# A change to a kernel

A Trainium2 kernel in raw Bass. Each change is traced through the code before it is run; then its result is given, and at the end why.

## The inputs

From the reference program:

~~~python
D_MODEL = 1024
BATCH = 1
SEQ = 512
DEPTH = 2
CHUNK = 64
Q_BLOCK = 128
N_MIXERS = 2
DIFF_HEADS = 8
DIFF_HEAD_DIM = D_MODEL // (2 * DIFF_HEADS)
SB_HEADS = 16
SB_HEAD_DIM = D_MODEL // SB_HEADS
N_GROUPS = 4
EXPERTS_PER_GROUP = 8
N_EXPERTS = N_GROUPS * EXPERTS_PER_GROUP
TOP_K = 2
EXPERT_HIDDEN = D_MODEL // 2
MOE_BLOCK = 128
RMS_EPS = 1e-6
SUBLN_EPS = 1e-5
MEM_LEN = 256
EPS = 1e-6
GLA_HEADS = 4
GLA_DV = 96
GLA_DK = 48
GLA_QK = GLA_HEADS * GLA_DK
GLA_WIDTH = GLA_HEADS * GLA_DV
GLA_GATE_RANK = 16
GLA_TAU = 16.0
GLA_CHUNK = 64
CONV_WIDTH = 256
CONV_K = 3
MLA_HEADS = 6
MLA_NOPE = 64
MLA_ROPE = 32
MLA_V = 64
MLA_Q_RANK = 256
MLA_KV_RANK = 256
MLA_WIDTH = MLA_HEADS * MLA_V
ROPE_BASE = 10000.0
D_MIX = GLA_WIDTH + CONV_WIDTH + MLA_WIDTH
MEM_HEADS = 4
MEM_HEAD_DIM = 128
MEM_INNER = MEM_HEADS * MEM_HEAD_DIM
IN_WIDTH = sum(IN_SPLITS)
_drawn_inputs = setup_inputs
def setup_inputs(seed=0):
    out = dict(first_inputs(seed))
    for name, value in second_inputs(seed + 1).items():
        if name != "x":
            out[name + "_2"] = value
    return out
def setup_inputs(seed=0):
    import zlib
    import numpy as np
    out = dict(_drawn_inputs(seed))
    spreads = {}
    factors = {'norm1_g': 3.373,
     'diff_lambda_k1': 8.0,
     'diff_lambda_q2': 8.0,
     'diff_subln_g': 3.934,
     'router_group_b': 5.185,
     'router_expert_b': 3.932,
     'gla_b_gate_2': 8.0,
     'gla_norm_2': 5.772,
     'mla_q_norm_2': 8.0,
     'mla_kv_norm_2': 8.0,
     'norm_xattn_2': 8.0,
     'norm_mem_2': 8.0,
     'norm_final_2': 2.826}
    for name, (base, spread) in spreads.items():
        noise = np.random.default_rng([zlib.crc32(name.encode()), seed]).standard_normal(out[name].shape)
        drawn = base * np.exp(spread * noise) if base else spread * noise
        out[name] = __import__('jax').numpy.asarray(drawn.astype(out[name].dtype))
    for name, factor in factors.items():
        out[name] = (out[name] * factor).astype(out[name].dtype)
    return out
~~~

## The kernel

This version passes the check below. Parts that the changes do not touch are left out, as marked.

~~~python
import math
from contextlib import ExitStack
import numpy as np
import concourse.bass as bass
from concourse import mybir
F32 = mybir.dt.float32
F32R = mybir.dt.float32r
I32 = mybir.dt.int32
ALU = mybir.AluOpType
ACT = mybir.ActivationFunctionType
AX = mybir.AxisListType.X
P = 128
D = 1024
S = 512
T = S // P
KD = D // P
DEPTH = 2
BANK = 512
BANKS = 8
SLOTS = 4
SLOT = 4096
# ... lines 22 to 26 left out
HD = 64
GROUPS = 4
PER_GROUP = 8
EXPERTS = GROUPS * PER_GROUP
HIDDEN = 512
KH = HIDDEN // P
ROWS = 64
MORE_BLOCKS = 2 * S // ROWS
MAX_BLOCKS = EXPERTS + MORE_BLOCKS
MIN_PAIRS = EXPERTS // 2
MAX_PAIRS = MAX_BLOCKS // 2
TABLE = MAX_BLOCKS + 4
MEM = 256
MT = MEM // P
GH, GDK, GDV, CHUNK = 4, 48, 96, 64
GQK, GV = GH * GDK, GH * GDV
CW = 256
MH, NOPE, ROPE, MV = 6, 64, 32, 64
MQ = NOPE + ROPE
RANK = 256
XH, XD = 4, 128
# ... lines 48 to 88 left out
    at, n = {}, 0
    for name, a in parts.items():
        at[name] = (n, a.shape[1])
# ... lines 92 to 96 left out
        self.kind, self.arg, self.fill, self.load, self.turn, self.residual = kind, arg, fill, load, turn, residual
        self.scaled, self.grouped, self.tiles_before = scaled, grouped, tiles_before
        self.updates = updates
def attention_steps(heads, ahead, per_head):
    steps = heads * T
    order = [(what, 0) for what in per_head]
# ... lines 103 to 113 left out
    order = []
# ... lines 115 to 123 left out
    at, fills = 0, {}
# ... lines 125 to 142 left out
def gla_fill(stage, what, h, part=0):
# ... lines 144 to 154 left out
AHEAD = 2
UNSCALED = ("mix", "xattn")
MOD_CHUNKS = 4
MOD_GROUPS = DEPTH * 6 * D // (MOD_CHUNKS * BANK)
MOD_EVERY = 6
MOD_FROM = 4
# ... lines 161 to 166 stand in the diff
        kinds += [("mod", layer), ("norm", ("first1", layer)), ("qkv", layer),
# ... lines 168 to 173 left out
    for layer in range(DEPTH):
# ... lines 175 to 178 left out
    kinds += [("final", 1)]
    fills = {
        "mod": 1, "norm": KD, "qkv": 24, "diff": len(diff_fills()), "stick": 0, "otrans": KD,
# ... lines 182 to 188 stand in the diff
        "qkv": [T * j + T - 1 for j in range(3 * D // BANK)],
        "project": [project_fills()["chunk", j, T - 1] for j in range(len(IN_CHUNKS))], "latent_up": [2 * T - 1, 4 * T - 1],
        "mix_out": [6, 7], "xq": [XH - 1], "x_out": [7],
    }
    plan, last_reader, fill, seen, residual, updates, scaled, grouped, tiles = [], [], 0, {}, None, 0, 0, 0, 0
    for kind, arg in kinds:
        plan.append(Stage(kind, arg, fill, len(last_reader), seen.get(kind, 0), residual,
                          scaled, grouped, tiles, updates))
# ... lines 197 to 203 stand in the diff
        if kind == "memory":
            tiles += MT
        seen[kind] = seen.get(kind, 0) + 1
        if (kind, arg) == ("mod", 1):
            continue
        for r in readers.get(kind, []):
# ... lines 210 to 216 stand in the diff
    return plan, last_reader
def build_program(nc, x, c, norm1_g, norm2_g, ada_w, ada_b, diff_w_in, diff_w_out,
# ... lines 219 to 226 left out
    plan, last_reader = plan_stages()
    ctx = ExitStack()
    with ctx:
        def sbuf(name, shape, dtype=F32):
            return ctx.enter_context(nc.sbuf_tensor(name, shape, dtype))
        def semaphore(name):
            return ctx.enter_context(nc.semaphore(name))
# ... lines 234 to 237 left out
        XN, XN_R = twofold("normed_by_token", [P, T, D])
        HT, HT_R = twofold("normed_by_feature", [P, KD, S])
        BIGA, BIGA_R = twofold("projections", [P, T * 3136])
        RING, RING_R = twofold("weight_ring", [P, SLOTS, SLOT])
        X = sbuf("residual", [P, T, D])
        GB = sbuf("gates", [P, 2, D])
        SCR, SCR_R = twofold("scratch", [P, 6144])
# ... lines 245 to 247 left out
        PS = ctx.enter_context(nc.psum_tensor("banks", [P, BANKS, BANK], F32))
# ... lines 249 to 255 left out
        ident = const("ident")
        ones = const("ones")
        SUMSQ = sbuf("sum_of_squares", [P, 32])
        RSTD = sbuf("reciprocal_rms", [P, 32])
# ... lines 260 to 270 left out
        WTS = sbuf("expert_weights", [P, 2, T])
        TABI = sbuf("slot_table", [P, 2, TABLE], I32)
        CTRL = sbuf("block_experts", [1, MAX_BLOCKS + 8], I32)
# ... lines 274 to 284 left out
        at = table_at["alibi"][0]
# ... lines 286 to 288 left out
        mod_d = nc.dram_tensor("modulation", [DEPTH, 6 * D], F32, kind="Internal").ap()
        y_d = nc.dram_tensor("y_rows", [2 * S, D], F32, kind="Internal").ap()
# ... lines 291 to 298 left out
        def full_wait(eng, n):
            eng.wait_ge(bank_full[n % BANKS], n // BANKS + 1)
        def drained_wait(eng, n):
            eng.wait_ge(bank_drained[n % BANKS], n // BANKS + 1)
        def free_wait(eng, n):
            if n >= BANKS:
                eng.wait_ge(bank_drained[n % BANKS], n // BANKS)
        def loaded_wait(eng, u):
            eng.wait_ge(slot_loaded[u % SLOTS], 16 * (u // SLOTS + 1))
        def bank(n):
            return PS[:, n % BANKS, :]
        def slot(u, width, k=KD):
            return RING[:, u % SLOTS, 0:k * width].rearrange("p (k n) -> p k n", k=k)
        def residual_wait(eng, stage, t=None):
            if stage.residual is None:
# ... lines 314 to 320 stand in the diff
                    drained_wait(eng, n + 2 * tile)
                    drained_wait(eng, n + 2 * tile + 1)
        residual_written = semaphore("residual_written")
        act_prepared = semaphore("act_prepared")
        dve_prepared = semaphore("dve_prepared")
        sumsq_ready = semaphore("sumsq_ready")
        rstd_ready = semaphore("rstd_ready")
        xn_ready = semaphore("xn_ready")
# ... lines 329 to 332 left out
        mod_columns_in = semaphore("mod_columns_in")
        mod_gates_in = semaphore("mod_gates_in")
# ... lines 335 to 363 left out
        experts_over = semaphore("experts_over")
        expert_banks_over = semaphore("expert_banks_over")
# ... lines 366 to 372 stand in the diff
        mixer_up = semaphore("mixer_up")
# ... lines 374 to 387 left out
        PARTS = 6
# ... lines 389 to 414 left out
        YB = SCR[:, 1536:2048]
        GE = SCR[:, 2048:2304]
        GR = SCR[:, 2304:2560]
        Y2 = [XN, HT.rearrange("p (t a) n -> p t (a n)", t=T)]
# ... lines 419 to 427 left out
        MEM_W = [BIGA[:, SLOT * n:SLOT * (n + 1)].rearrange("p (k n) -> p k n", k=KD) for n in range(2)]
        MEMT = BIGA[:, 8192:10240].rearrange("p (t n) -> p t n", t=MT)
        MEM_OUT = BIGA[:, 8192:10240]
        MEM_K = MEM_OUT[:, 0:XH * MEM].rearrange("p (h s) -> p h s", h=XH)
        MEM_V = MEM_OUT[:, XH * MEM:].rearrange("p (t n) -> p t n", t=MT)
        MEMHT = BIGA[:, 10240:12288].rearrange("p (k s) -> p k s", k=KD)
# ... lines 434 to 490 left out
        ROUTE = {}
        at = 0
        for name, dims in (("logits", (T, 36)), ("gmax", (T,)), ("gshift", (T, 4)), ("gexp", (T, 4)), ("gsum", (T,)),
# ... lines 494 to 498 left out
                           ("count", (32,)), ("nblocks", (32,)), ("upto", (32,)), ("first", (32,)), ("over", (T, 32)),
# ... lines 500 to 506 stand in the diff
                v = v.rearrange("p (a b) -> p a b", a=dims[0])
            if len(dims) == 3:
# ... lines 509 to 515 stand in the diff
        HALF_ROWS = [slice(HD * m, HD * m + OUTS) for m in range(2)]
        def gains(stage):
            which, layer = stage.arg
# ... lines 519 to 523 left out
        def lane_columns(stage, k):
            if stage.arg[0] == "first2":
                h, j = divmod(k, KD // 2)
                return slice(BANK * h + j, BANK * (h + 1), KD // 2)
            return slice(k, D, KD)
# ... lines 529 to 533 left out
        def group_stored(eng, g):
            eng.wait_ge(mod_stored[g % 2], 16 * (g // 2 + 1))
# ... lines 536 to 585 left out
        def unit_width(stage, i):
            return BANK
        def rounded_slot(u, width):
            return RING_R[:, (u % SLOTS) * SLOT:(u % SLOTS) * SLOT + KD * width].rearrange("p (k n) -> p k n", k=KD)
# ... lines 590 to 595 stand in the diff
        @block.sync
        def _(sp):
# ... lines 598 to 606 left out
            def load_early(stage, units):
                for i in units:
                    width, k, src = whole_loads(stage)[i]
                    u = stage.load + 2 * i
                    full_wait(sp, last_reader[u - SLOTS])
                    sp.dma_start(slot(u, width, k), src).then_inc(slot_loaded[u % SLOTS], 16)
                    loaded_early.add(u)
            for stage in plan:
                layer = stage.arg
                def modulation_columns(layer, quarters):
                    for q, part in quarters:
                        columns, row = MODC[:, q, :], mod_d[layer, part * D:(part + 1) * D]
                        if q < 2:
                            sp.dma_start(columns, row.rearrange("(p k) -> p k", p=P)).then_inc(mod_columns_in, 16)
# ... lines 621 to 634 stand in the diff
                    residual_wait(sp, stage)
                    modulation_gates(1)
                if stage.kind == "attn_out":
                    if layer:
                        drained_wait(sp, plan[[p.kind for p in plan].index("route")].fill)
                    by_lane = RW.rearrange("p (h k) n -> p h k n", h=2)
                    with nc.allow_non_contiguous_dma(reason="narrow router weights"):
                        for h in range(2):
                            rows = slice(BANK * h, BANK * (h + 1))
                            sp.dma_start(by_lane[:, h, :, 0:GROUPS], router_group_w[layer][rows].rearrange("(p k) n -> p k n", p=P)).then_inc(router_in, 16)
                            sp.dma_start(by_lane[:, h, :, GROUPS:], router_expert_w[layer][rows].rearrange("(p k) n -> p k n", p=P)).then_inc(router_in, 16)
                    sp.dma_start(RB[:, 0:GROUPS], router_group_b[layer].partition_broadcast(P)).then_inc(router_in, 16)
# ... lines 647 to 653 stand in the diff
                    if stage.arg == 1:
                        for t in range(T):
                            sp.wait_ge(residual_written, stage.updates + t + 1)
                            sp.dma_start(out[0].rearrange("(t p) n -> p t n", p=P)[:, t, :], X[:, t, :]).then_inc(stored, 16)
# ... lines 658 to 709 left out
                if stage.kind == "experts":
# ... lines 711 to 720 left out
                    for n in range(2 * PARTS):
# ... lines 722 to 724 left out
                        if n == 2 * SLOTS:
                            normed = stage_of("norm", ("first2", layer))
                            for t in range(T):
                                sp.wait_ge(xn_ready, normed.tiles_before + t + 1)
                                sp.dma_start(xn_d[t * P:(t + 1) * P, :], XN[:, t, :]).then_inc(xn_stored, 16)
                            full_wait(sp, stage_of("route", layer).fill)
                            drained_wait(sp, stage_of("route", layer).fill)
                        if n == 2 * SLOTS + 2:
                            sp.wait_ge(xn_stored, 16 * T * (layer + 1))
                        sp.dma_start(part_at(n, 4 if n % PARTS < 4 else 2), expert_parts(n // PARTS)[n % PARTS]).then_inc(s.loaded[n], 16)
                    sp.wait_ge(blocks_ready, layer + 1)
                    later_pairs = sp.value_load(CTRL[0:1, MAX_BLOCKS + 1:MAX_BLOCKS + 2], min_val=MIN_PAIRS - 1, max_val=MAX_PAIRS - 1)
                    with sp.Fori(0, later_pairs) as b:
                        for i in range(2):
                            e = sp.value_load(CTRL[0:1, bass.ds(2 * b + (i + 3), 1)], min_val=0, max_val=EXPERTS - 1)
# ... lines 740 to 746 stand in the diff
                last.then_inc(bank_full[n % BANKS], 1)
            pe.wait_ge(inputs_in, 16 * N_FIRST)
            for stage in plan:
# ... lines 750 to 762 left out
                def logit_products(route, m):
                    n = route.fill
                    if m == 0:
                        free_wait(pe, n)
                        pe.wait_ge(router_in, 96 * (route.arg + 1))
                    for k in (2 * m, 2 * m + 1):
                        drained_wait(pe, n - KD + k)
                    for k in (2 * m, 2 * m + 1):
                        last = pe.matmul(bank(n)[HALF_ROWS[k % 2], :], RW[:, k, :], HT[:, k, :], start=m == 0, stop=m == KD // 2 - 1, skip_group_check=True)
# ... lines 772 to 777 stand in the diff
                            pe.wait_ge(dve_prepared, 1)
                            mod_bias(plan[0].fill, 0)
# ... lines 780 to 783 left out
                        free_wait(pe, n)
                        for t in range(tiles):
                            if k == 0 and stage.arg[0] in UNSCALED:
                                residual_wait(pe, stage, t)
                            elif k == 0:
                                pe.wait_ge(xn_ready, stage.tiles_before + t + 1)
# ... lines 790 to 797 stand in the diff
                    return rounded_slot(u0 + 2 * i + 1, unit_width(stage, i)), rounded_slot(u0 + 2 * i, unit_width(stage, i))
# ... lines 799 to 801 left out
                def split_fill(n, out_ap, left, right):
                    free_wait(pe, n)
# ... lines 804 to 822 left out
                if stage.kind == "xq":
                    w = slot(u0, BANK)
                    loaded_wait(pe, u0)
                    for j in range(XH):
                        n = f0 + j
                        free_wait(pe, n)
                        for k in range(KD):
                            if j == 0:
                                drained_wait(pe, f0 - KD + k)
# ... lines 832 to 849 stand in the diff
                        fill_done(last, n)
                if stage.kind == "diff":
# ... lines 852 to 854 left out
                    for what, s in diff_order():
# ... lines 856 to 870 left out
                        rows = slice(i * P, (i + 1) * P)
# ... lines 872 to 957 left out
                if stage.kind == "route":
# ... lines 959 to 976 left out
                    for m in range(KD // 2):
                        n = f0 + 3 + m
                        free_wait(pe, n)
                        for k in (2 * m, 2 * m + 1):
                            for t in range(MT):
                                at = MEM * (k % 2) + t * P
# ... lines 983 to 990 left out
                if stage.kind == "experts":
# ... lines 992 to 998 left out
                    pe.wait_ge(blocks_ready, layer + 1)
# ... lines 1000 to 1006 stand in the diff
                                h = n % 2
                                w = PART_AT[PARTS * i + n].rearrange("p (k n) -> p k n", k=4)
                                pe.wait_ge(s.loaded[PARTS * i + n], 16 * b + 16)
# ... lines 1010 to 1022 left out
                            pe.wait_ge(s.y_out, 2 * b + (i + 1))
                            for h in range(2):
                                w = PART_AT[PARTS * i + 4 + h].rearrange("p (k n) -> p k n", k=2)
                                pe.wait_ge(s.loaded[PARTS * i + 4 + h], 16 * b + 16)
                                for j in range(2):
                                    for half in range(2):
# ... lines 1029 to 1034 stand in the diff
                    def rank_turns(n):
                        free_wait(pe, n)
# ... lines 1037 to 1203 left out
        def _(act):
            own = [0]
            def settle(instruction):
                own[0] += 1
                instruction.then_inc(act_done, 1)
                act.wait_ge(act_done, own[0])
            def drained(instruction, n):
                instruction.then_inc(bank_drained[n % BANKS], 1)
# ... lines 1212 to 1220 left out
            def unit_high(stage, i):
                if i == stage.units:
                    return
                u, width = stage.load + 2 * i, unit_width(stage, i)
                loaded_wait(act, u)
                if u + 1 >= SLOTS:
                    full_wait(act, last_reader[u + 1 - SLOTS])
                act.copy(rounded_slot(u + 1, width), slot(u, width)).then_inc(slot_loaded[(u + 1) % SLOTS], 16)
# ... lines 1229 to 1246 left out
            for stage in plan:
# ... lines 1248 to 1251 left out
                def squares(stage):
# ... lines 1253 to 1266 stand in the diff
                    act.wait_ge(memory_in, 48 * (layer + 1))
                    for t in range(MT):
                        last = act.activation(MEMHT[:, 4 * t:4 * t + 4, :].rearrange("p k s -> p (k s)"), MEMT[:, t, :], ACT.Square,
                                              accum_out=SUMSQ[:, MEM_AT + t:MEM_AT + t + 1])
                    last.then_inc(sumsq_ready, 1)
                if stage.kind == "final" or stage.kind == "norm" and stage.arg[0] not in UNSCALED:
                    squares(stage)
                if stage.kind == "final" and layer == 0:
# ... lines 1275 to 1281 stand in the diff
                    if stage.arg == ("first1", 0):
# ... lines 1283 to 1399 left out
                if stage.kind == "experts":
                    s = blocks[layer]
# ... lines 1402 to 1430 stand in the diff
                        for n in [made["chunk", m, t] for m in chunks for t in range(T)] + [made[what] for what in also]:
# ... lines 1432 to 1538 left out
        def _(pool):
            own = [0]
            def settle(instruction):
                own[0] += 1
                instruction.then_inc(pool_done, 1)
                pool.wait_ge(pool_done, own[0])
            def rstd(n, width, eps, ready, at=0):
                settle(pool.tensor_scalar(RSTD[:, at:at + n], SUMSQ[:, at:at + n], 1.0 / width, eps, ALU.mult, ALU.add))
                pool.tensor_tensor(RSTD[:, at:at + n], RSTD[:, at:at + n], const("minus_half")[:, 0:n], ALU.pow).then_inc(ready, 1)
            def store_group(g):
                layer, cols = mod_group(g)
                pool.dma_start(mod_d[layer, cols].rearrange("(j n) -> j n", j=MOD_CHUNKS), MOD_ROW[g % 2][0:P:32, :]).then_inc(mod_stored[g % 2], 16)
            pool.wait_ge(inputs_in, 16 * N_FIRST)
            for stage in plan:
                layer = stage.arg
# ... lines 1554 to 1560 stand in the diff
                        own[0] += 1
                        pool.wait_ge(pool_done, own[0])
                        pool.tensor_scalar(QUERY_SCALE, RSTD[:, 0:T], XD ** -0.5, None, ALU.mult).then_inc(rstd_ready, 1)
                    else:
                        rstd(T if stage.kind == "final" else gains(stage)[1], D, 1e-6, rstd_ready)
                if stage.kind == "norm" and stage.arg == ("first1", 0):
                    drained_wait(pool, plan[0].fill)
# ... lines 1568 to 1638 left out
        def _(dve):
            own = [0]
            def settle(instruction):
                own[0] += 1
                instruction.then_inc(dve_done, 1)
                dve.wait_ge(dve_done, own[0])
            def drained(instruction, n):
                instruction.then_inc(bank_drained[n % BANKS], 1)
            def unit_low_half(stage, i):
                if i == stage.units:
                    return
                u, width = stage.load + 2 * i, unit_width(stage, i)
                loaded_wait(dve, u + 1)
                dve.tensor_tensor(rounded_slot(u, width), slot(u, width), rounded_slot(u + 1, width).bitcast(F32), ALU.subtract).then_inc(unit_low, 1)
# ... lines 1653 to 1665 left out
            settle(dve.tensor_tensor(CCOL[:, 2, :], CCOL[:, 3, :], CCOL[:, 0, :], ALU.mult))
# ... lines 1667 to 1672 stand in the diff
                if stage.kind == "mod" and layer == 1:
# ... lines 1674 to 1687 stand in the diff
                    product = product_after(stage)
# ... lines 1689 to 1695 stand in the diff
                        shift_and_gain(0, 0).then_inc(dve_prepared, 1)
                        dve.wait_ge(dve_prepared, 2)
                    for k in range(1, KD, 2):
# ... lines 1699 to 1703 left out
                        else:
                            drained(dve.tensor_scalar(dst, src_ap, gain[:, k:k + 1], shift[:, k:k + 1], ALU.mult, ALU.add), n)
# ... lines 1706 to 1712 stand in the diff
                        dve.scalar_tensor_tensor(X[:, t, :], X[:, t, :], RSTD[:, t:t + 1], GB[:, 0, :], ALU.mult, ALU.mult).then_inc(residual_written, 1)
                if stage.kind == "qkv" and layer == 0:
# ... lines 1715 to 1800 left out
                if stage.kind in ("otrans", "mtrans", "xtrans"):
                    order = turn_order(stage)
                    for i in range(1, len(order), 2):
# ... lines 1804 to 1809 left out
                        if product_after(stage):
                            chunk_low_half(product_after(stage), order[i - 1], i - 1)
                            chunk_low_half(product_after(stage), c, i)
                    if stage.kind == "otrans":
# ... lines 1814 to 1820 stand in the diff
                            cols = slice(half * BANK, (half + 1) * BANK)
                            full_wait(dve, n)
                            if stage.kind == "attn_out":
                                gated_y = SCR[:, 5120 + half * BANK:5120 + (half + 1) * BANK]
# ... lines 1825 to 1835 stand in the diff
                        return v.to_broadcast([P, T, n])
# ... lines 1837 to 1843 left out
                    drained(dve.tensor_copy(RT("by_feature")[HALF_ROWS[1], :], bank(f0)[HALF_ROWS[1], :]), f0)
# ... lines 1845 to 1928 left out
                if stage.kind == "experts":
# ... lines 1930 to 1934 left out
                    n_pairs = dve.value_load(CTRL[0:1, 0:1], min_val=MIN_PAIRS, max_val=MAX_PAIRS)
# ... lines 1936 to 1939 left out
                    with dve.Fori(0, n_pairs) as b:
                        for i in range(2):
# ... lines 1942 to 1946 left out
                            dve.tensor_tensor(GR, GR, PS[:, 1, 0:HIDDEN // 2], ALU.mult).then_inc(s.silu_steps, 1)
                            dve.wait_ge(s.silu_steps, 6 * b + (3 * i + 3))
                            dve.wait_ge(s.used, 2 * PARTS * b + (PARTS * i + 4))
                            dve.tensor_tensor(HID, GR, PS[:, 2, 0:HIDDEN // 2], ALU.mult).then_inc(s.hidden, 1)
                            dve.wait_ge(s.rows_turned, 2 * b + (i + 2))
# ... lines 1952 to 1966 stand in the diff
                    settle(last)
# ... lines 1968 to 2192 left out
~~~

## The check

Each version is built for the chip and then run in the instruction-level simulator with its race detector on. The run must end, and the outputs must be finite and agree with the reference within bounds. A version can fail by a data race, a semaphore race, a deadlock, NaN or inf, wrong values, a read of memory that it has not written, or a refusal by the build. The simulator fills memory that was never written with NaN and refuses most reads of bytes that still belong to an earlier tile. The race detector takes semaphore waits and drains, with what follows from them, as order. Queue order serves between TensorE's matmuls and transposes, except in the row-tile case below; on another engine it does not order a compute instruction's write after an earlier compute instruction's read, whatever the distance. It also counts as data races, when nothing orders them, two engines on one PSUM bank and 32-partition quadrant, reads included; two matmuls from different row tiles of one tiling mode into one bank and quadrant; and two Pool instructions in which different Q7 cores both read or both write the same 16 partitions, the cores being counted from each operand's start partition. A wait on an engine's compute instruction covers its earlier compute instructions. Most reads of SBUF or PSUM bytes last written under another tensor's name are refused, padding included.

## Change 1, to the kernel above

~~~diff
--- before.py
+++ after.py
@@ -161,6 +161,8 @@
 N_FIRST = 4
 N_MIXER = 7
 N_LATE = 2 + 4 + 9
+def by_tile(kind, arg):
+    return (kind, arg) in (("norm", ("first1", 1)), ("final", 0)) or kind == "norm" and arg[0] == "first2"
 def plan_stages():
     kinds = []
     for layer in range(DEPTH):
@@ -182,7 +184,7 @@
         "attn_out": 8, "memory": 0, "route": 4 + KD // 2, "experts": 0, "combine": 0, "final": 0,
         "project": len(project_fills()), "latent_up": 4 * T, "latent": MH * (2 + 3 * T),
         "gla": GH * 6, "conv": 2, "mtrans": KD, "mix_out": 8,
-        "xq": XH, "xkv": XH + MT, "xattn": 3 * XH * T, "xtrans": XH, "x_out": 8,
+        "xq": XH, "xkv": MT, "xattn": 3 * XH * T, "xtrans": XH, "x_out": 8,
     }
     readers = {
         "diff": [diff_fills()["mod", g] for g in range(1, MOD_GROUPS) for _ in range(MOD_CHUNKS)], "attn_out": [6, 7],
@@ -197,7 +199,7 @@
         plan[-1].units = UNITS.get((kind, arg), 0)
         plan[-1].units_before = sum(stage.units for stage in plan[:-1])
         plan[-1].splits_before = KD * sum(stage.units > 0 for stage in plan[:-1])
-        scaled += kind in ("norm", "memory", "final")
+        scaled += T if by_tile(kind, arg) else kind in ("norm", "memory", "final")
         grouped += (kind in ("otrans", "latent_up")) + GH * (kind == "gla")
         if kind == "norm" and arg[0] not in UNSCALED:
             tiles += T
@@ -210,7 +212,9 @@
             last_reader += [fill + r] * (2 if (kind, arg) in UNITS else 1)
         if kind in ("attn_out", "mix_out", "x_out"):
             residual = ("fills", fill)
-        if kind in ("combine", "final"):
+        if (kind, arg) == ("final", 0):
+            residual = ("finals", T)
+        elif kind in ("combine", "final"):
             updates += T
             residual = ("updates", updates)
         fill += fills[kind]
@@ -314,7 +318,9 @@
                 return
             how, n = stage.residual
             tiles = range(T) if t is None else [t]
-            if how == "updates":
+            if how == "finals":
+                eng.wait_ge(final_written, tiles[-1] + 1)
+            elif how == "updates":
                 eng.wait_ge(residual_written, n - T + 1 + tiles[-1])
             else:
                 for tile in tiles:
@@ -366,7 +372,8 @@
         memory_in = semaphore("memory_in")
         memory_stored = semaphore("memory_stored")
         rows_back = [semaphore(f"rows_back{t}") for t in range(T)]
-        weighted = semaphore("weighted")
+        final_written = semaphore("final_written")
+        memory_keys_full = semaphore("memory_keys_full")
         gain_in = semaphore("gain_in")
         mixer_in = semaphore("mixer_in")
         tail_split = semaphore("tail_split")
@@ -500,7 +507,7 @@
                            ("place", (T, 32)), ("blockof", (T, 32)), ("picked", (T, 32)), ("places_of", (2, T)),
                            ("blocks_of", (2, T)), ("places", (2 * T, P)), ("blocks", (2 * T, TABLE)), ("empty", (TABLE,)),
                            ("target", (TABLE,)), ("source", (TABLE,)), ("past", (MORE_BLOCKS, 32)), ("expert", (MORE_BLOCKS,)),
-                           ("pairs", (1,)), ("by_feature", (S,))):
+                           ("pairs", (1,))):
             size = math.prod(dims)
             v = SCR[:, at:at + size]
             if len(dims) == 2:
@@ -509,7 +516,8 @@
                 v = v.rearrange("p (a b c) -> p a b c", a=dims[0], b=dims[1])
             ROUTE[name] = v
             at += size
-        assert at <= 6144
+        assert at <= 4096
+        ROUTE["by_feature"] = SCR[:, 4096:4096 + S]
         def RT(name):
             return ROUTE[name]
         OUTS = GROUPS + EXPERTS
@@ -590,6 +598,13 @@
         def product_after(stage, steps=1):
             after = [p for p in plan[plan.index(stage):] if p.kind != "memory"][steps]
             return after if after.units else None
+        KEYS_AFTER = MIN_PAIRS // 4
+        KEY_BANKS = PS[:, 5:7, :].rearrange("p b n -> p (b n)")
+        G2 = GB[:, 1, 0:BANK]
+        def next_product(stage):
+            return next(p for p in plan[plan.index(stage):] if p.units)
+        def next_normed(stage):
+            return next(p for p in plan[plan.index(stage):] if by_tile(p.kind, p.arg))
         def stage_of(kind, layer):
             return next(stage for stage in plan if (stage.kind, stage.arg) == (kind, layer))
         block = ctx.enter_context(nc.Block())
@@ -621,14 +636,16 @@
                         else:
                             sp.dma_start(columns.rearrange("p (h k) -> p h k", h=2), row.rearrange("(h p k) -> p h k", h=2, p=P)).then_inc(mod_columns_in, 16)
                 def modulation_gates(layer):
-                    for which, part in enumerate((2, 5)):
-                        sp.dma_start(GB[:, which, :], mod_d[layer, part * D:(part + 1) * D].partition_broadcast(P)).then_inc(mod_gates_in, 16)
+                    sp.dma_start(GB[:, 0, :], mod_d[layer, 2 * D:3 * D].partition_broadcast(P)).then_inc(mod_gates_in, 16)
+                    for h in range(2):
+                        rows = slice(ROWS * h, ROWS * (h + 1))
+                        sp.dma_start(G2[rows, :], mod_d[layer, 5 * D + BANK * h:5 * D + BANK * (h + 1)].partition_broadcast(ROWS)).then_inc(mod_gates_in, 16)
                 if stage.kind == "mod" and layer == 0:
                     bias_row(0)
                     for i in range(MOD_CHUNKS):
                         sp.dma_start(FIRST_ADA[i], ada_rows(0, i)).then_inc(first_ada_in[i], 16)
                 if stage.kind == "mod" and layer == 1:
-                    load_early(stage_of("qkv", 1), range(2))
+                    load_early(stage_of("qkv", 1), [1])
                     for g in range(3, MOD_GROUPS):
                         group_stored(sp, g)
                     modulation_columns(1, ((0, 0), (1, 1), (2, 3), (3, 4)))
@@ -647,7 +664,7 @@
                     sp.dma_start(RB[:, GROUPS:], router_expert_b[layer].rearrange("g e -> (g e)").partition_broadcast(P)).then_inc(router_in, 16)
                 if stage.kind == "final" and stage.arg == 0:
                     sp.dma_start(GB[:, 0, :], final_norm_g.partition_broadcast(P)).then_inc(gain_in, 16)
-                    load_early(stage_of("project", 0), range(2))
+                    load_early(stage_of("project", 0), [1])
                 if stage.kind == "final" and stage.arg == 1:
                     residual_wait(sp, stage)
                     sp.dma_start(GB[:, 0, :], norm_final_2.partition_broadcast(P)).then_inc(gain_in, 16)
@@ -740,7 +757,14 @@
                             for n, src in enumerate(expert_parts(e)):
                                 sp.wait_ge(s.used, 2 * PARTS * b + (PARTS * i + n + 1))
                                 sp.dma_start(part_at(PARTS * i + n, 4 if n < 4 else 2), src).then_inc(s.loaded[PARTS * i + n], 16)
+                    product = next_product(stage)
+                    sp.wait_ge(s.used, 2 * PARTS * later_pairs + (product.load % SLOTS + 1) * 2)
+                    load_early(product, [0])
                     sp.wait_ge(expert_banks_over, 2 * (layer + 1))
+                    sp.wait_ge(experts_over, layer + 1)
+                    for t in range(T):
+                        for j in range(2):
+                            sp.dma_start(Y2[j][:, t, :], y_d[j * S + t * P:j * S + (t + 1) * P, :]).then_inc(rows_back[t], 16)
         @block.tensor
         def _(pe):
             def fill_done(last, n):
@@ -772,6 +796,24 @@
                     return last
                 if stage.kind == "norm":
                     _, tiles, _, _ = gains(stage)
+                    if by_tile(stage.kind, stage.arg) or stage.arg == ("mix", 0):
+                        rows = X if stage.arg[0] in UNSCALED else XN
+                        early = range(KD - 2)
+                        order = [(t, k) for chunks in (early, range(KD - 2, KD)) for t in range(T - 1) for k in chunks]
+                        for t, k in order + [(T - 1, k) for k in range(KD)]:
+                            n = f0 + k
+                            if k == 0 and stage.arg[0] in UNSCALED:
+                                residual_wait(pe, stage, t)
+                            elif k == 0:
+                                pe.wait_ge(xn_ready, stage.tiles_before + t + 1)
+                            if t == 0:
+                                free_wait(pe, n)
+                            last = pe.transpose(bank(n)[:, t * P:(t + 1) * P], rows[:, t, lane_columns(stage, k)], ident)
+                            if t == T - 1:
+                                fill_done(last, n)
+                                if stage.arg[0] == "first2" and k % 2 and k > 1:
+                                    logit_products(stage_of("route", stage.arg[1]), k // 2 - 1)
+                        continue
                     for k in range(KD):
                         n = f0 + k
                         if stage.arg == ("first1", 0) and k == KD - 1:
@@ -790,8 +832,6 @@
                             rows = X if stage.arg[0] in UNSCALED else XN
                             last = pe.transpose(bank(n)[:, t * P:(t + 1) * P], rows[:, t, lane_columns(stage, k)], ident)
                         fill_done(last, n)
-                        if stage.arg[0] == "first2" and k % 2 and k > 1:
-                            logit_products(stage_of("route", stage.arg[1]), k // 2 - 1)
                 def unit_ready(i):
                     loaded_wait(pe, u0 + 2 * i + 1)
                     pe.wait_ge(unit_low, stage.units_before + i + 1)
@@ -832,18 +872,8 @@
                             last = pe.matmul(bank(n), w[:, k, j * P:(j + 1) * P], HT[:, k, :], start=k == 0, stop=k == KD - 1)
                         fill_done(last, n)
                 if stage.kind == "xkv":
-                    turned_at = f0 - 1 - KD // 2
-                    pe.wait_ge(memory_in, 48 * (layer + 1))
-                    for j in range(XH):
-                        n = f0 + j
-                        free_wait(pe, n)
-                        for k in range(KD):
-                            if j == 0 and k % 2 == 0:
-                                drained_wait(pe, turned_at + k // 2)
-                            last = pe.matmul(bank(n)[:, 0:MEM], MEM_W[0][:, k, j * P:(j + 1) * P], MEMHT[:, k, :], start=k == 0, stop=k == KD - 1)
-                        fill_done(last, n)
                     for t in range(MT):
-                        n = f0 + XH + t
+                        n = f0 + t
                         free_wait(pe, n)
                         for k in range(KD):
                             last = pe.matmul(bank(n), MEMHT[:, k, t * P:(t + 1) * P], MEM_W[1][:, k, :], start=k == 0, stop=k == KD - 1)
@@ -1000,7 +1030,7 @@
                     n_pairs = pe.value_load(CTRL[0:1, 0:1], min_val=MIN_PAIRS, max_val=MAX_PAIRS)
                     pe.wait_ge(s.gathered, 16)
                     rows_by_feature()
-                    with pe.Fori(0, n_pairs) as b:
+                    def pair(b):
                         for i in range(2):
                             pe.wait_ge(s.rows_ready, 2 * b + (i + 1))
                             for n in range(4):
@@ -1029,6 +1059,19 @@
                                         last = pe.matmul(PS[ROWS * half:ROWS * (half + 1), 4, :], HIDT[:, j, h, :], w[:, j, BANK * half:BANK * (half + 1)],
                                                          start=h == 0 and j == 0, stop=h == 1 and j == 1, skip_group_check=True)
                                 last.then_inc(s.used, 1)
+                    def memory_keys():
+                        for m in range(KD // 2):
+                            drained_wait(pe, f0 - 1 - KD // 2 + m)
+                        pe.wait_ge(memory_in, 48 * (layer + 1))
+                        for j in range(XH):
+                            for k in range(KD):
+                                last = pe.matmul(KEY_BANKS[:, MEM * j:MEM * (j + 1)], MEM_W[0][:, k, j * P:(j + 1) * P], MEMHT[:, k, :], start=k == 0, stop=k == KD - 1)
+                        last.then_inc(memory_keys_full, 1)
+                    with pe.Fori(0, KEYS_AFTER) as b:
+                        pair(b)
+                    memory_keys()
+                    with pe.Fori(KEYS_AFTER, n_pairs) as b:
+                        pair(b)
                     pe.wait_ge(expert_banks_over, 2 * (layer + 1))
                 if stage.kind == "project":
                     made = {what: f0 + n for what, n in project_fills().items()}
@@ -1253,14 +1296,17 @@
                     for t in range(T):
                         residual_wait(act, stage, t)
                         last = act.activation(XN[:, t, :], X[:, t, :], ACT.Square, accum_out=SUMSQ[:, t:t + 1])
-                    last.then_inc(sumsq_ready, 1)
+                        if by_tile(stage.kind, stage.arg):
+                            last.then_inc(sumsq_ready, 1)
+                    if not by_tile(stage.kind, stage.arg):
+                        last.then_inc(sumsq_ready, 1)
                 def memory_out():
                     before = [p for p in plan[:plan.index(stage)] if p.kind == "xkv"][-1]
                     for t in range(MT):
-                        n = before.fill + XH + t
+                        n = before.fill + t
                         full_wait(act, n)
                         drained(act.copy(MEM_V[:, t, :], bank(n)), n)
-                    for n in range(before.fill, before.fill + XH + MT):
+                    for n in range(before.fill, before.fill + MT):
                         drained_wait(act, n)
                     act.dma_start(memory_d[before.arg], MEM_OUT).then_inc(memory_stored, 16)
                 if stage.kind == "memory":
@@ -1275,7 +1321,7 @@
                     memory_out()
                 if stage.kind == "norm":
                     _, tiles, gain, shift = gains(stage)
-                    if product_after(stage):
+                    if product_after(stage) and stage.arg not in (("first1", 1), ("mix", 0)):
                         unit_high(product_after(stage), 0)
                     if stage.arg == ("first1", 1):
                         memory_out()
@@ -1402,29 +1448,22 @@
                     act.wait_ge(blocks_ready, layer + 1)
                     n_pairs = act.value_load(CTRL[0:1, 0:1], min_val=MIN_PAIRS, max_val=MAX_PAIRS)
                     act.sem_inc(s.y_out, 1)
-                    with act.Fori(0, n_pairs) as b:
+                    def pair(b):
                         for i in range(2):
                             act.wait_ge(s.used, 2 * PARTS * b + (PARTS * i + 2))
                             act.activation(GE, PS[:, 1, 0:HIDDEN // 2], ACT.Exp, scale=-1.0).then_inc(s.gate_exp, 1)
                             act.wait_ge(s.hidden_turned, 2 * b + (i + 1))
                             act.copy(HIDT.rearrange("p j h s -> p (j h s)"), PS[:, 3, 0:2 * P]).then_inc(s.hidden_ready, 1)
-                            act.wait_ge(s.used, 2 * PARTS * b + (PARTS * i + 6))
-                            act.wait_ge(s.y_free, 2 * b + (i + 1))
-                            act.copy(YB, PS[:, 4, :]).then_inc(s.y_out, 1)
+                    with act.Fori(0, KEYS_AFTER) as b:
+                        pair(b)
+                    act.wait_ge(memory_keys_full, layer + 1)
+                    act.copy(MEM_OUT[:, 0:XH * MEM], KEY_BANKS)
+                    with act.Fori(KEYS_AFTER, n_pairs) as b:
+                        pair(b)
                     act.drain().then_inc(expert_banks_over, 1)
                 if stage.kind == "combine":
                     act.wait_ge(expert_banks_over, 2 * (layer + 1))
-                    act.wait_ge(experts_over, layer + 1)
-                    for t in range(T):
-                        for j in range(2):
-                            act.dma_start(Y2[j][:, t, :], y_d[j * S + t * P:j * S + (t + 1) * P, :]).then_inc(rows_back[t], 16)
-                    for t in range(T):
-                        act.wait_ge(rows_back[t], 32 * (layer + 1))
-                        act.mul(Y2[0][:, t, :], Y2[0][:, t, :], WTS[:, 0, t:t + 1]).then_inc(weighted, 1)
-                    before = plan[plan.index(stage) - 1]
-                    for j in range(XH):
-                        full_wait(act, before.fill + j)
-                        drained(act.copy(MEM_K[:, j, :], bank(before.fill + j)[:, 0:MEM]), before.fill + j)
+                    unit_high(next_product(stage), 0)
                 if stage.kind == "project":
                     made = {what: f0 + n for what, n in project_fills().items()}
                     def silu(at, width, chunks, also=()):
@@ -1554,7 +1593,11 @@
                 if stage.kind == "memory":
                     pool.wait_ge(sumsq_ready, stage.scaled + 1)
                     rstd(MT, D, 1e-6, rstd_ready, MEM_AT)
-                if stage.kind in ("norm", "final"):
+                if by_tile(stage.kind, stage.arg):
+                    for t in range(T):
+                        pool.wait_ge(sumsq_ready, stage.scaled + t + 1)
+                        rstd(1, D, 1e-6, rstd_ready, t)
+                elif stage.kind in ("norm", "final"):
                     pool.wait_ge(sumsq_ready, stage.scaled + 1)
                     if stage.kind == "norm" and stage.arg[0] == "xattn":
                         rstd(T, D, 1e-6, pool_done)
@@ -1667,6 +1710,13 @@
             dve.tensor_copy(CB, CCOL[:, 2, :].unsqueeze(2).to_broadcast([P, KD, 32])).then_inc(dve_prepared, 1)
             for stage in plan:
                 f0, layer = stage.fill, stage.arg
+                def tile_normed(normed, t):
+                    dve.wait_ge(rstd_ready, normed.scaled + t + 1)
+                    if normed.kind == "final":
+                        dve.wait_ge(gain_in, 16)
+                        dve.scalar_tensor_tensor(X[:, t, :], X[:, t, :], RSTD[:, t:t + 1], GB[:, 0, :], ALU.mult, ALU.mult).then_inc(final_written, 1)
+                    else:
+                        dve.tensor_scalar(XN[:, t, :], X[:, t, :], RSTD[:, t:t + 1], None, ALU.mult).then_inc(xn_ready, 1)
                 def shift_and_gain(layer, q):
                     dve.tensor_copy(COLS[:, q, :], MODC[:, q, :])
                     return dve.scalar_tensor_tensor(COLS[:, q + 1, :], MODC[:, q + 1, :], 1.0, GCOL[:, q + layer, :], ALU.add, ALU.mult)
@@ -1674,14 +1724,9 @@
                     dve.wait_ge(mod_columns_in, 128)
                     shift_and_gain(1, 0)
                     settle(shift_and_gain(1, 2))
-                if stage.kind == "norm" and stage.arg == ("first2", 0):
-                    dve.wait_ge(mod_columns_in, 64)
-                    settle(shift_and_gain(0, 2))
                 if stage.kind == "norm":
                     src, tiles, gain, shift = gains(stage)
-                    if stage.arg[0] == "first2":
-                        dve.memset(RT("by_feature")[32:64, :], 0.0)
-                    if stage.arg[0] not in UNSCALED:
+                    if stage.arg[0] not in UNSCALED and not by_tile(stage.kind, stage.arg):
                         dve.wait_ge(rstd_ready, stage.scaled + 1)
                         for t in range(tiles):
                             dve.tensor_scalar(XN[:, t, :], src[:, t, :], RSTD[:, t:t + 1], None, ALU.mult).then_inc(xn_ready, 1)
@@ -1689,7 +1734,7 @@
                     if stage.arg == ("first1", 0):
                         full_wait(dve, plan[0].fill)
                         drained(dve.tensor_copy(MOD_ROW[0], bank(plan[0].fill)), plan[0].fill)
-                    if product:
+                    if product and stage.arg not in (("first1", 1), ("mix", 0)):
                         unit_low_half(product, 0)
                     if stage.arg == ("first1", 0):
                         dve.wait_ge(mod_columns_in, 32)
@@ -1706,7 +1751,7 @@
                         if product:
                             chunk_low_half(product, k - 1)
                             chunk_low_half(product, k)
-                if stage.kind == "final":
+                if stage.kind == "final" and stage.arg:
                     dve.wait_ge(rstd_ready, stage.scaled + 1)
                     dve.wait_ge(gain_in, 16 * (stage.turn + 1))
                     for t in range(T):
@@ -1814,7 +1859,7 @@
                         unit_low_half(product_after(stage), 1)
                 if stage.kind in ("attn_out", "mix_out", "x_out"):
                     if stage.kind == "attn_out":
-                        dve.wait_ge(mod_gates_in, 32 * (layer + 1))
+                        dve.wait_ge(mod_gates_in, 48 * (layer + 1))
                     for t in range(T):
                         for half in range(2):
                             n = f0 + 2 * t + half
@@ -1825,11 +1870,19 @@
                                 settle(dve.tensor_tensor(gated_y, bank(n), GB[:, 0, cols], ALU.mult))
                                 drained(dve.tensor_tensor(X[:, t, cols], X[:, t, cols], gated_y, ALU.add), n)
                                 if (t, half) == (1, 1):
+                                    dve.memset(RT("by_feature")[32:64, :], 0.0)
+                                    if layer == 0:
+                                        dve.wait_ge(mod_columns_in, 64)
+                                        settle(shift_and_gain(0, 2))
                                     dve.wait_ge(rstd_ready, stage.scaled)
                                     for m in range(MT):
                                         dve.tensor_scalar(MEMT[:, m, :], MEMT[:, m, :], RSTD[:, MEM_AT + m:MEM_AT + m + 1], None, ALU.mult).then_inc(xn_ready, 1)
                             else:
                                 drained(dve.tensor_tensor(X[:, t, cols], X[:, t, cols], bank(n), ALU.add), n)
+                        if stage.kind == "attn_out" and t:
+                            tile_normed(next_normed(stage), t - 1)
+                    if stage.kind == "attn_out":
+                        tile_normed(next_normed(stage), T - 1)
                 if stage.kind == "route":
                     def over(name, n, inner=None):
                         v = RT(name).unsqueeze(2)
@@ -1952,15 +2005,19 @@
                             dve.tensor_tensor(XGT, turned, gains_at, ALU.mult).then_inc(s.rows_scaled, 1)
                             dve.wait_ge(s.rows_scaled, 2 * b + (i + 2))
                             dve.tensor_tensor(XGT, XGT, shifts_at, ALU.add).then_inc(s.rows_ready, 1)
+                            dve.wait_ge(s.used, 2 * PARTS * b + (PARTS * i + 6))
+                            dve.wait_ge(s.y_free, 2 * b + (i + 1))
+                            dve.tensor_tensor(YB, PS[:, 4, :], G2, ALU.mult).then_inc(s.y_out, 1)
                     dve.drain().then_inc(expert_banks_over, 1)
                 if stage.kind == "combine":
+                    unit_low_half(next_product(stage), 0)
                     for t in range(T):
                         dve.wait_ge(rows_back[t], 32 * (layer + 1))
-                        dve.wait_ge(weighted, T * layer + t + 1)
-                        y1, y2 = Y2[0][:, t, :], Y2[1][:, t, :]
-                        settle(dve.scalar_tensor_tensor(y1, y2, WTS[:, 1, t:t + 1], y1, ALU.mult, ALU.add))
-                        settle(dve.tensor_tensor(y1, y1, GB[:, 1, :], ALU.mult))
-                        dve.tensor_tensor(X[:, t, :], X[:, t, :], y1, ALU.add).then_inc(residual_written, 1)
+                        settle(dve.scalar_tensor_tensor(X[:, t, :], Y2[0][:, t, :], WTS[:, 0, t:t + 1], X[:, t, :], ALU.mult, ALU.add))
+                        dve.scalar_tensor_tensor(X[:, t, :], Y2[1][:, t, :], WTS[:, 1, t:t + 1], X[:, t, :], ALU.mult, ALU.add).then_inc(residual_written, 1)
+                        if t:
+                            tile_normed(next_normed(stage), t - 1)
+                    tile_normed(next_normed(stage), T - 1)
                 def rotate(dst1, dst2, x1, x2, cos, sin, tmp):
                     for out_ap, a, table in ((tmp[0], x1, cos), (tmp[1], x2, sin), (tmp[2], x2, cos), (tmp[3], x1, sin)):
                         last = dve.tensor_tensor(out_ap, a, table, ALU.mult)
~~~

### Trace

1. Hunks in order.
- `by_tile`, plan: four `scaled` counts for `first1` 1, `first2` and `final` 0. `xkv` falls from XH+MT=6 fills to MT=2. `final` 0 gets residual kind "finals".
- Semaphores: `final_written` and `memory_keys_full` added, `weighted` removed.
- SCR: `by_feature` fixed at columns 4096:4608, with `assert at <= 4096`.
- Helpers: `KEYS_AFTER`=4, `KEY_BANKS` = banks 5 and 6, `G2` = GB[:,1,0:512], `next_product`, `next_normed`.
- SP: three gate DMAs per layer, unit 0 loaded at the end of experts, y rows read back by SP.
- PE: tile-major transposes, key products between two expert loops.
- ACT: sumsq per tile, key copy, `unit_high` in combine, no YB copy.
- Pool: rstd per tile.
- DVE: `tile_normed`, the YB multiply by G2, combine without the gate, memset and `shift_and_gain(0, 2)` moved into attn_out.

2. Do the per-tile counts match? ACT increments `sumsq_ready` once per tile. Pool waits `scaled + t + 1` and runs `rstd(1, ..., t)`, giving four `rstd_ready`. DVE waits `normed.scaled + t + 1`. Memory adds one and the other norms one, as planned. `residual_written` gets 4+4 from the combines, and `final` 1 adds four; `final` 0 no longer increments it, and its plan branch no longer adds `updates`. The counts agree.

3. Can attn_out → `first2` deadlock? DVE order: drain fills 0,1; 2,3; norm tile 0; drain 4,5; norm tile 1; drain 6,7; norm tiles 2 and 3. Tile 0 needs ACT's square after fills 0 and 1, already drained. PE transposes chunks 0..5 of tiles 0..2 first, then 6,7 of those, then tile 3. Banks of chunks 6,7 are freed by fills 6,7, before tile 2's norm. No DVE step in attn_out waits on these transposes. `xn_ready` order also holds: memory's MT increments come at (1,1), ahead of tile 0. Logit group m=0 follows tile 3's chunk 3, when fills f0+0 and f0+1 are complete and can drain. No cycle.

4. Does splitting a bank's transposes over time lose data? The Trainium skill's PSUM page says `first_mm` clears bits and keeps data, so four transposes at disjoint columns survive.

5. Are keys in banks 5 and 6 safe? Before them PE waits four `drained_wait(pe, f0 - 1 - KD // 2 + m)`: experts' f0 is route's f0+8, so these are route fills +3..+6, the MEMHT turns. `memory_in` 48 covers MEM_W. Each j accumulates fully before the next j clears the bank's bits. Printed expert banks are 1, 2, 3 and 4; the bank of `rows_by_feature` is left out. ACT waits `memory_keys_full`, and its 1024-column copy spans two banks, fp32 to SBUF. PE's later use of those banks waits `expert_banks_over`.

6. The copy goes to BIGA 8192:9216, over MEMT. MEMT's last readers are PE turns earlier than the keys, so the PE semaphore covers them. Who orders the copy before `act.dma_start(memory_d..., MEM_OUT)`? ACT issues `act.drain().then_inc(expert_banks_over, 1)` after it and waits for both drains in combine. That is an order. `drained_wait` over MEM_V's two fills covers the other half.

7. Split loops: b runs 0..3 and 4..n_pairs-1, n_pairs ≥ 16, on PE and ACT. DVE runs one loop of n_pairs. The wait values use absolute b, so they agree on both sides. At the split PE waits for nothing from ACT after block 7 except earlier work, and ACT waits for keys which PE issues then. No cycle.

8. YB on DVE: it waits used 12b+6i+6 and `y_free`, reads bank 4 and G2, one PSUM input, writes SBUF. G2 rows 0..63 carry gate columns 0..511 and rows 64..127 columns 512..1023, matching `PS[ROWS * half:..., 4, :]`. Does `y_out` become a semaphore race, ACT giving the first 1 and DVE the rest? DVE's first increment needs used 6, which needs PE past `y_out` ≥ 1, met by ACT alone. Ordered. DVE waits `rows_turned` 2b+i+2 before YB; of the `y_out` counts, PE's current down product waits only for the previous one. The placement of the next row turn is left out; it was already needed before the next `rows_ready`. GE reuse: ACT's next Exp follows next-block gate matmuls, which wait `rows_ready`, issued on DVE after HID.

9. G2 arrival: `mod_gates_in` 48 per layer, waited in attn_out. Layer 1's overwrite sits behind `residual_wait(sp, stage)`, hence behind DVE's combine 0.

10. Unit 0 load: 8 ring parts, two per slot. With u%4=0 the wait is 12·later_pairs+2, with 3 it is +8; both cover the last pair's parts in that slot. ACT's write to slot u+1 follows `expert_banks_over`, whose DVE drain follows the final used 12·n_pairs. SP loads unit 1 later; DVE does unit 0's low half in combine, and the norm stages skip exactly those two args. `unit_low` keeps its order.

11. Combine: SP waits `expert_banks_over` and `experts_over` before loading XN and HT, so PE's weight reads there are over. DVE settles the first product, then adds the second and signals. ACT squares into XN[t] only after `residual_written`, when Y2[0] of that tile is consumed. HT is rewritten only after full fills, which need tile 3's norm. `final` 0 writes X[t] after rstd, thus after the square; it waits `gain_in` 16, issued by SP without waiting on DVE's `final`. PE's `mix` waits `final_written` t+1.

12. Moved memset at (1,1): SCR 4096:4608 is clear of `gated_y` at 5120 up. Whether ROUTE's other arrays fit in 4096 depends on omitted entries; the printed ones are about 2900 words. Layer 0's column DMAs for `mod_columns_in` 64 are in omitted SP lines; SP's printed attn_out work has no wait on DVE's later stages. Neither place shows a failure.

13. PE's removed xkv waits for `memory_in` and for the drains of the MEMHT turns reappear in `memory_keys`, earlier on PE. Fills f0, f0+1 free through `free_wait`, and `memory_out` drains exactly those two.

14. No fault is established. The riskiest new access is the key copy into BIGA and its DMA, closed by ACT's drain and `expert_banks_over`. What remains is in omitted lines: the assert and banks 5 and 6. The forecast is a pass.

Verdict before the run: it passes the check (chance of passing: 77 in 100).

### Result

The version failed with a data race.

~~~text
RaceCondition: Single-core race (core 0)
READ(columns) without proper synchronization with prior op WRITE(columns) which is DVE instruction #657, but this READ is only synchronized with DVE instructions through #656.
Prior Instruction I-11857 : DVE TensorCopy wait:S[mod_columns_in]>=128 out=[dt.float32@columns_set:[[32, 128], [1, 8]]] in=[dt.float32@modulation_columns_set:[[32, 128], [1, 8]]] 
Current Instruction I-8862 : ACT Activation wait:S[bank_full0]>=26 out=[dt.float32@normed_by_feature_set:[[4096, 128], [1, 512]]] in=[dt.float32@banks_set:[[4096, 128], [1, 512]], dt.float32@columns_set:[[32, 128], [1, 1]], dt.float32@columns_set+8:[[32, 128], [1, 1]], 0] func=ActivationFunctionType.Identity  update:S[bank_drained0]++1
~~~

## Trying a fix

ACT's Identity activation writes HT from bank 0 and reads shift and gain at `columns_set` +0 and +8. It is ordered only through DVE #656, while DVE TensorCopy #657, waiting for `mod_columns_in` 128, writes the shift. That copy is `shift_and_gain(1, 0)` in DVE's `mod` 1 stage. Formerly DVE normalised `first1` 1 after it, so `xn_ready`, PE's transposes and `bank_full` carried the order to ACT. The change puts all four `tile_normed` calls in combine 0, ahead of `mod` 1, so `bank_full0` no longer covers the columns. A repair must write them before the last tile's `xn_ready`. Combine 0 serves: its `rows_back` waits follow ACT's expert drain, which protects the old columns. The moved `shift_and_gain(0, 2)` already precedes its tiles.

~~~diff
--- before.py
+++ after.py
@@ -1721,8 +1721,4 @@
                     dve.tensor_copy(COLS[:, q, :], MODC[:, q, :])
                     return dve.scalar_tensor_tensor(COLS[:, q + 1, :], MODC[:, q + 1, :], 1.0, GCOL[:, q + layer, :], ALU.add, ALU.mult)
-                if stage.kind == "mod" and layer == 1:
-                    dve.wait_ge(mod_columns_in, 128)
-                    shift_and_gain(1, 0)
-                    settle(shift_and_gain(1, 2))
                 if stage.kind == "norm":
                     src, tiles, gain, shift = gains(stage)
@@ -2018,4 +2014,8 @@
                         if t:
                             tile_normed(next_normed(stage), t - 1)
+                    if layer == 0:
+                        dve.wait_ge(mod_columns_in, 128)
+                        shift_and_gain(1, 0)
+                        settle(shift_and_gain(1, 2))
                     tile_normed(next_normed(stage), T - 1)
                 def rotate(dst1, dst2, x1, x2, cos, sin, tmp):
~~~

PE completes every `first1` 1 bank only after tile 3's `xn_ready`, which now follows the settled columns, so `bank_full` covers both ACT operands. All four `residual_written` increments precede the new wait, and SP issues the layer 1 column DMAs before its printed `residual_wait`, so no printed cycle appears. The counts stay unchanged. The risks are a wait in left-out SP or Pool lines and a second race among the change's many moved accesses. Chance of passing: 77 in 100.

The patched version passed the check.

The run confirms the repair under this check; no chip was run. The patch cures the fault: the settled columns now precede tile 3's `xn_ready`, on which every `bank_full` of that norm depends. It keeps the tile-by-tile normalisation, but tile 3's now also waits for the column DMAs, which SP issues in its `mod` 1 stage. The run ended, so no wait in the left-out SP or Pool lines closes a cycle with the new one. The move was not the only possible repair, although the text before the run says that a repair must write the columns before the last tile's `xn_ready`: a semaphore raised after the column writes, on which ACT waits before it reads them, would order these accesses too.

## Why change 1 failed

The rule is in the message: a read must be synchronised with the write before it, and a semaphore wait covers an engine's instructions only up to the one that raised it. The Trainium skill's page "Trainium Architecture — The Big Picture" calls unsynced concurrent access to the same memory a real hazard. Before the change the settled copies stood ahead of the `xn_ready` increments on DVE. A chip could be harmed: ACT could shift or scale with layer 0's columns.

The trace in hindsight. Step 12's statements on space and on the moved column work hold, but they cover only half of the question. It looked at the moved memset for free space and at the moved `shift_and_gain(0, 2)` for its DMA wait, and did not ask why the latter moved: norms were now published before the old place of the column computation. The sister call `shift_and_gain(1, 0)` stood in the diff as unmoved context, under the kernel's printed `if stage.kind == "mod" and layer == 1:`, and no step visited it.

Step 11 came close. It traced combine through the norm to "HT is rewritten only after full fills, which need tile 3's norm", but treated those fills as the only input of the evacuation. The scale and bias operands were not checked.

The printed `kinds += [("mod", layer), ("norm", ("first1", layer)), ("qkv", layer),` with `tile_normed(next_normed(stage), T - 1)` in combine shows that tile work now precedes `mod` 1 on DVE. Step 14's "What remains is in omitted lines" was therefore false. The patched version moves the sister call into combine 0, ahead of the last tile's normalisation.

To carry over. When a producer is hoisted to an earlier stage, list everything that the consumer's wait on it used to cover by program order, here the scale and bias columns, and check that each of those writes moved with it or is ordered before the consumer's read in another way.
